# A change to a kernel

A Trainium2 kernel in Tile. Each change is traced through the code before it is run; then its result is given, and at the end why.

## The inputs

From the reference program:

~~~python
D_MODEL = 1024
BATCH = 1
SEQ = 512
DEPTH = 2
D_MIX = D_MODEL
HG_HEADS = 4
HG_DK = 128
HG_DV = 128
HG_W = HG_HEADS * HG_DV
HG_CHUNK = 64
NSA_HEADS = 8
NSA_KV_HEADS = 2
NSA_DH = 64
NSA_G = NSA_HEADS // NSA_KV_HEADS
NSA_W = NSA_HEADS * NSA_DH
KV_W = NSA_KV_HEADS * NSA_DH
CMP_BLOCK = 32
CMP_STRIDE = 16
CMP_HIDDEN = 128
SLC_BLOCK = 64
SLC_TOPK = 16
SLC_Q_BLOCK = 64
WINDOW = 512
Q_BLOCK = 128
FORCE_SCORE = 1e4
ROPE_THETA = 500000.0
ROPE_DIM = NSA_DH // 4
PLE_DIM = 256
RMS_EPS = 1e-6
IN_SPLITS = (HG_W,) * 5 + (NSA_W,) + (KV_W,) * 6 + (3 * NSA_HEADS, NSA_W)
IN_COLS = 5 * HG_W + NSA_W + 6 * KV_W + 3 * NSA_HEADS + NSA_W
N_MIXERS = 3
MEM_LEN = 256
DA_HEADS = 8
DA_HEAD_DIM = 64
DA_QBLOCK = 128
ROPE_THETA_2 = 10000.0
POOL_WINDOWS = (2, 4, 8, 16)
POOL_GROUPS = len(POOL_WINDOWS)
POOL_GROUP_DIM = D_MODEL // POOL_GROUPS
RET_HEADS = 4
RET_QK_DIM = D_MODEL // RET_HEADS
RET_V_DIM = 2 * RET_QK_DIM
RET_CHUNK = 128
XA_HEADS = 4
D_FF = 2816
LN_EPS = 1e-5
def setup_inputs(seed=0):
    out = dict(first_inputs(seed))
    for name, value in second_inputs(seed + 1).items():
        if name != "x":
            out[name + "_2"] = value
    return out
def setup_inputs(seed=0):
    import zlib
    import numpy as np
    out = dict(_drawn_inputs(seed))
    spreads = {}
    factors = {'norm_g': 2.875,
     'hgrn_onorm_g': 6.525,
     'nsa_qnorm_g': 8.0,
     'nsa_knorm_g': 8.0,
     'cmp_pe': 6.379,
     'ple_norm_g': 7.566,
     'da_lam_k_2': 2.735,
     'da_subln_g_2': 23.909,
     'pool_b_2': 4.067,
     'pool_scale_2': 25.389}
    for name, (base, spread) in spreads.items():
        noise = np.random.default_rng([zlib.crc32(name.encode()), seed]).standard_normal(out[name].shape)
        drawn = base * np.exp(spread * noise) if base else spread * noise
        out[name] = __import__('jax').numpy.asarray(drawn.astype(out[name].dtype))
    for name, factor in factors.items():
        out[name] = (out[name] * factor).astype(out[name].dtype)
    return out
~~~

## The kernel

This version passes the check below. Parts that the changes do not touch are left out, as marked.

~~~python
from contextlib import ExitStack, contextmanager
import numpy as np
import concourse.bass as bass
import concourse.tile as tile
from concourse import mybir
F32 = mybir.dt.float32
F32R = mybir.dt.float32r
BF16 = mybir.dt.bfloat16
I32 = mybir.dt.int32
AF = mybir.ActivationFunctionType
OP = mybir.AluOpType
AX = mybir.AxisListType.X
PSUM = bass.MemoryType.PSUM
DRAM = bass.MemoryType.DRAM
T, D, FF = 512, 1024, 2816
SQ2 = 2.0 ** 0.5
NEG = -1.0e30
UN = 1024
C_HQ, C_HF, C_HI, C_HGO, C_HZ, C_NQ = 0, 512, 1024, 1536, 2048, 2560
C_KCM, C_VCM, C_KSL, C_VSL, C_KWN, C_VWN = 3072, 3200, 3328, 3456, 3584, 3712
C_GATE, C_NZ = 3840, 3864
ROPE1_INV = [0x3F800000, 0x3E4693AF, 0x3D1A08C8, 0x3BEEF74E,
# ... lines 23 to 28 left out
POOL_WINDOWS = (2, 4, 8, 16)
def _f32bits(v):
    return np.array(v, np.uint32).view(np.float32)
# ... lines 32 to 68 left out
class Net:
    def __init__(s, tc, d, y, specs):
# ... lines 71 to 78 left out
        s.ps = s.stack.enter_context(tc.tile_pool(name="ps", bufs=1, space=PSUM))
        s.dr = s.stack.enter_context(tc.tile_pool(name="dr", bufs=1, space=DRAM))
# ... lines 81 to 83 left out
    def pool(s, name, bufs):
        return s.stack.enter_context(s.tc.tile_pool(name=name, bufs=bufs))
    @contextmanager
    def scope(s, name, bufs=1):
        with s.tc.tile_pool(name=name, bufs=bufs) as p:
            yield p
    def g(s):
        return s.ps.tile([128, 512], F32, name="g", bufs=3)
    def a(s):
        return s.ps.tile([128, 512], F32, name="a", bufs=2)
    def o(s):
        return s.ps.tile([128, 512], F32, name="o", bufs=1)
    def t(s):
        return s.ps.tile([128, 512], F32, name="t", bufs=2)
    def load_const(s, pool, name, dt=F32):
        a = s.d[name]
        ct = pool.tile(list(a.shape), dt, name="c_" + name)
        s.nc.sync.dma_start(ct, a)
        return ct
    def raw(s, key, idx, r0, nk, cols):
        n = nk * len(cols)
        s.specs.setdefault(key, []).append((idx, r0, nk, cols))
        off = s.woff.get(key, 0)
        s.woff[key] = off + 128 * n
        ap = s.d[key]
        st = s.w.tile([128, UN], F32, name="wst", bufs=3)
        s.nc.sync.dma_start(st[:, :n], bass.AP(tensor=ap.tensor, offset=ap.offset + off,
                                               ap=[[n, 128], [1, n]]))
        return st, n
    def unit(s, key, idx, r0, nk, cols, lo="dve"):
        st, n = s.raw(key, idx, r0, nk, cols)
        hi = s.w.tile([128, UN], F32R, name="whi", bufs=6)
        lw = s.w.tile([128, UN], F32R, name="wlo", bufs=6)
        s.nc.scalar.activation(hi[:, :n], st[:, :n], AF.Copy)
        if lo == "dve":
            s.nc.vector.tensor_sub(lw[:, :n], st[:, :n], hi[:, :n])
        else:
            s.nc.gpsimd.scalar_tensor_tensor(lw[:, :n], st[:, :n], 1.0, hi[:, :n],
                                             op0=OP.mult, op1=OP.subtract)
        v = lambda x: x[:, :n].rearrange("p (k c) -> p k c", k=nk)
        return v(hi), v(lw)
    def mm(s, out, lhsT, rhs, start=True, stop=True):
        s.nc.tensor.matmul(out, lhsT, rhs, start=start, stop=stop)
    def mm3(s, out, a, b, start, stop):
        s.mm(out, a[0], b[0], start, False)
        s.mm(out, a[0], b[1], False, False)
        s.mm(out, a[1], b[0], False, stop)
    def split_ps(s, hi, lo, ps, scale=None):
        nc = s.nc
        if scale is None:
            nc.scalar.activation(hi, ps, AF.Copy)
            nc.vector.tensor_sub(lo, ps, hi)
        else:
            nc.scalar.activation(hi, ps, AF.Copy, scale=scale)
            nc.vector.scalar_tensor_tensor(lo, ps, scale, hi, op0=OP.mult, op1=OP.subtract)
    def rsqrt(s, v, n, scale, eps, p=128, post=None):
        nc = s.nc
        a = s.sm.tile([128, n], F32, name=f"rs_a{n}")[:p]
        y = s.sm.tile([128, n], F32, name=f"rs_y{n}")[:p]
        t = s.sm.tile([128, n], F32, name=f"rs_t{n}")[:p]
        nc.vector.tensor_scalar(a, v, scale, eps, op0=OP.mult, op1=OP.add)
        nc.vector.tensor_scalar(y.bitcast(I32), a.bitcast(I32), -0.5, float(0x5F3759DF),
                                op0=OP.mult, op1=OP.add)
        for _ in range(3):
            if n == 1:
                nc.vector.scalar_tensor_tensor(t, y, a, y, op0=OP.mult, op1=OP.mult)
            else:
                nc.vector.tensor_mul(t, y, y)
                nc.vector.tensor_mul(t, t, a)
            nc.vector.tensor_scalar(t, t, -0.5, 1.5, op0=OP.mult, op1=OP.add)
            nc.vector.tensor_mul(y, y, t)
        return y
    def row(s, name, key, off, n=1024, pool=None):
        ap = s.d[key]
        r = (pool or s.rows).tile([128, n], F32, name=name)
        s.nc.sync.dma_start(r, bass.AP(tensor=ap.tensor, offset=ap.offset + off, ap=[[0, 128], [1, n]]))
        return r
    def open_x(s):
        s.Xcm = s.tc.tile_pool(name="xp", bufs=1)
        p = s.Xcm.__enter__()
        s.X = p.tile([128, 4, 1024], F32, name="X")
        return s.X
    def close_x(s):
        s.Xcm.__exit__(None, None, None)
        s.Xcm = s.X = None
    def spill_x(s):
        buf = s.dr.tile([4, 128, 1024], F32, name="xbuf", bufs=2)
        for t in range(4):
            s.nc.sync.dma_start(buf[t], s.X[:, t])
        return buf
    def fetch_x(s, buf):
        s.open_x()
        for t in range(4):
            s.nc.sync.dma_start(s.X[:, t], buf[t])
    def new_xT(s):
        s.xT = (s.xt.tile([128, 8, 512], F32R, name="xh"), s.xt.tile([128, 8, 512], F32R, name="xl"))
        return s.xT
    def to_T(s, src, t, k0, dst):
        ps = s.t().rearrange("p (j c) -> p j c", j=4)
        for j in range(4):
            s.nc.tensor.transpose(ps[:, j], src[:, j * 128:(j + 1) * 128], s.ident)
        ts = slice(t * 128, (t + 1) * 128)
        s.split_ps(dst[0][:, k0:k0 + 4, ts], dst[1][:, k0:k0 + 4, ts], ps)
    def rms_tile(s, t, G, junk, xT):
        nc = s.nc
        ss = s.sm.tile([128, 2], F32, name="ss")
        for h in range(2):
            j = junk.tile([128, 512], F32, name="junk", bufs=1)
            nc.scalar.activation(j, s.X[:, t, h * 512:(h + 1) * 512], AF.Square, accum_out=ss[:, h:h + 1])
        ms = s.sm.tile([128, 1], F32, name="ms")
        nc.vector.tensor_add(ms, ss[:, 0:1], ss[:, 1:2])
        rs = s.rsqrt(ms, 1, 1.0 / D, 1e-6)
        xn = junk.tile([128, 1024], F32, name="xn", bufs=2)
        nc.vector.scalar_tensor_tensor(xn, s.X[:, t], rs, G, op0=OP.mult, op1=OP.mult)
        for q in range(2):
            s.to_T(xn[:, q * 512:(q + 1) * 512], t, q * 4, xT)
    def ln_tile(s, t, ST, G, B, xT):
        nc = s.nc
        X = s.X[:, t]
        mv = s.sm.tile([128, 2], F32, name="mv")
        nc.vector.bn_aggr(mv, ST[:, t])
        rs = s.rsqrt(mv[:, 1:2], 1, 1.0, 5e-6)
        nc.vector.scalar_tensor_tensor(X, X, mv[:, 0:1], G, op0=OP.subtract, op1=OP.mult)
        nc.vector.scalar_tensor_tensor(X, X, rs, B, op0=OP.mult, op1=OP.add)
        if xT is not None:
            for q in range(2):
                s.to_T(X[:, q * 512:(q + 1) * 512], t, q * 4, xT)
    def fm(s, key, idx, cols, halves=False, ps=None, lo="dve"):
        wh, wl = s.unit(key, idx, 0, 8, cols, lo)
        ps = (ps or s.g)()
        for a, b in ((0, 256), (256, 512)) if halves else ((0, 512),):
            for k in range(8):
                s.mm3(ps[:, a:b], (wh[:, k], wl[:, k]), (s.xT[0][:, k, a:b], s.xT[1][:, k, a:b]),
                      k == 0, k == 7)
        return ps
    def tm_units(s, key, idx, cols, nk=8, lo="dve"):
        per = UN // len(cols)
        us = []
        for r0 in range(0, nk, per):
            n = min(per, nk - r0)
            wh, wl = s.unit(key, idx, r0, n, cols, lo)
            us += [(wh[:, j], wl[:, j]) for j in range(n)]
        return us
    def tm(s, xT, us, t, ps, k0=0):
        ts = slice(t * 128, (t + 1) * 128)
        n = len(us)
        for k in range(n):
            s.mm3(ps, (xT[0][:, k0 + k, ts], xT[1][:, k0 + k, ts]), us[k], k == 0, k == n - 1)
    def out_proj(s, key, idx, yT, evac, lo="dve"):
        for c in range(2):
            us = s.tm_units(key, idx, list(range(c * 512, (c + 1) * 512)), lo=lo)
            for t in range(4):
                ps = s.g()
                s.tm(yT, us, t, ps)
                evac(t, c, ps)
    def block1(s, i, xsrc):
        nc, d = s.nc, s.d
        with s.scope(f"n{i}") as junk:
            G = s.row("G", "norm_g", i * D, pool=junk)
# ... lines 243 to 248 left out
        with s.scope(f"L{i}") as L:
            gates = L.tile([128, 4, 24], F32, name="gates")
            yh = L.tile([128, 4, 4, 128], F32, name="yh")
            with s.scope(f"H{i}") as H:
                s.hgrn(i, H, L, yh)
                sets = [s.nsa_set(i, kvh, L) for kvh in range(2)]
            with s.scope(f"N{i}") as N:
                cmp = s.compress(i, N, L, gates)
                yn = L.tile([128, 4, 512], F32, name="vy", bufs=1)
                with s.scope(f"A{i}") as A:
                    gh, gz = s.gates_fm(i, N, A)
                    for kvh in range(2):
                        s.nsa_attn(kvh, sets[kvh], cmp, gates, yn, A)
                    yT = s.new_xT()
                    for h in range(4):
                        ps = s.t().rearrange("p (j c) -> p j c", j=4)
                        for t in range(4):
                            nc.tensor.transpose(ps[:, t], yh[:, t, h], s.ident)
                        f = A.tile([128, 512], F32, name="f", bufs=2)
                        nc.vector.tensor_mul(f, ps.rearrange("p j c -> p (j c)"), gh[:, h])
                        nc.scalar.activation(yT[0][:, h], f, AF.Copy)
                        nc.vector.tensor_sub(yT[1][:, h], f, yT[0][:, h])
                    for t in range(4):
                        ts = slice(t * 128, (t + 1) * 128)
                        ps = s.t().rearrange("p (j c) -> p j c", j=4)
                        for j in range(4):
                            nc.tensor.transpose(ps[:, j], yn[:, t, j * 128:(j + 1) * 128], s.ident)
                        f = A.tile([128, 4, 128], F32, name="f", bufs=2)
                        nc.vector.tensor_mul(f, ps, gz[:, :, ts])
                        nc.scalar.activation(yT[0][:, 4:8, ts], f, AF.Copy)
                        nc.vector.tensor_sub(yT[1][:, 4:8, ts], f, yT[0][:, 4:8, ts])
        s.fetch_x(buf)
        with s.scope(f"P{i}") as P:
            G = s.row("G", "ple_norm_g", i * D, pool=P)
            pT = [P.tile([128, 2, 512], F32R, name=n) for n in ("pTh", "pTl")]
            st = P.tile([128, 2, 512], F32, name="pst")
            nc.sync.dma_start(st, d["pT"][i])
            nc.scalar.activation(pT[0], st, AF.Copy)
            nc.vector.tensor_sub(pT[1], st, pT[0])
            def evac(t, c, ps):
                x = s.X[:, t, c * 512:(c + 1) * 512]
                nc.vector.tensor_add(x, ps, x)
# ... lines 291 to 294 left out
            for c in range(2):
                cols = list(range(c * 512, (c + 1) * 512))
                up = s.tm_units("w_pp", (i,), cols, nk=2)
                pps = []
                for t in range(4):
                    ps = s.a()
                    s.tm(pT, up, t, ps)
                    pp = P.tile([128, 512], F32, name="pp", bufs=4)
                    nc.scalar.activation(pp, ps, AF.Copy)
                    pps.append(pp)
                us = s.tm_units("w_pg", (i,), cols)
                for t in range(4):
                    ps = s.g()
                    s.tm(s.xT, us, t, ps)
                    sg = P.tile([128, 512], F32, name="sg", bufs=2)
                    nc.scalar.activation(sg, ps, AF.Sigmoid)
                    x = s.X[:, t, c * 512:(c + 1) * 512]
                    nc.vector.tensor_mul(sg, sg, pps[t])
                    nc.vector.tensor_add(x, x, sg)
    def hgrn(s, i, H, L, yh):
        nc = s.nc
        k = H.tile([128, 4, 512], F32, name="hk")
        e = H.tile([128, 4, 512], F32, name="he", bufs=1)
        b = H.tile([128, 4, 512], F32, name="hb")
        v = L.tile([128, 4, 512], F32, name="vy", bufs=1)
        lvm = s.load_const(H, "lvmask", I32)
        ones = H.tile([128, 128], F32, name="ones")
        nc.vector.memset(ones, 1.0)
        on = s.row("on", "hgrn_onorm_g", i * 128, 128)
        if i:
            lb = H.tile([128, 2, 4], F32, name="lb")
            nc.sync.dma_start(lb, s.d["lbT"])
            dl = s.sm.tile([128, 4], F32, name="dl")
            nc.vector.tensor_sub(dl, lb[:, 1], lb[:, 0])
            oml = s.sm.tile([128, 4], F32, name="oml")
            nc.scalar.activation(oml, dl, AF.Sigmoid, scale=-1.0)
            ab = s.sm.tile([128, 4], F32, name="ab")
            nc.scalar.activation(ab, dl, AF.Abs)
            nc.scalar.activation(ab, ab, AF.Exp, scale=-1.0)
            nc.scalar.activation(ab, ab, AF.Ln, bias=1.0)
            la = s.sm.tile([128, 4], F32, name="la")
            nc.vector.scalar_tensor_tensor(la, dl, 0.0, ab, op0=OP.min, op1=OP.subtract)
            lc = s.sm.tile([128, 4], F32, name="lc")
            nc.vector.tensor_sub(lc, la, dl)
        for h in range(4):
            ps = s.fm("w_in", (i,), list(range(C_HF + h * 128, C_HF + (h + 1) * 128)), halves=True)
            nc.scalar.activation(k[:, h], ps, AF.Sigmoid, scale=-1.0)
            nc.scalar.activation(e[:, h], ps, AF.Abs)
            nc.vector.tensor_scalar(b[:, h], ps, 0.0, None, op0=OP.min)
            if i:
                nc.vector.tensor_scalar(k[:, h], k[:, h], oml[:, h:h + 1], None, op0=OP.mult)
        us = s.tm_units("w_in", (i,), list(range(C_HI, C_HI + 512)))
        for t in range(4):
            ps = s.g()
            s.tm(s.xT, us, t, ps)
            nc.scalar.activation(v[:, t], ps, AF.Copy)
        nc.scalar.activation(e, e, AF.Exp, scale=-1.0)
        nc.scalar.activation(e, e, AF.Ln, bias=1.0)
        for h in range(4):
            nc.vector.tensor_sub(b[:, h], b[:, h], e[:, h])
        if i:
            for h in range(4):
                nc.vector.tensor_scalar(b[:, h], b[:, h], lc[:, h:h + 1], None, op0=OP.add)
                nc.vector.tensor_scalar(e[:, h], b[:, h], la[:, h:h + 1], None, op0=OP.subtract)
            for h in range(4):
                nc.vector.tensor_scalar(b[:, h], b[:, h], la[:, h:h + 1], None, op0=OP.max)
            nc.scalar.activation(e, e, AF.Abs)
            nc.scalar.activation(e, e, AF.Exp, scale=-1.0)
            nc.scalar.activation(e, e, AF.Ln, bias=1.0)
            for h in range(4):
                nc.vector.tensor_add(b[:, h], b[:, h], e[:, h])
        q = H.tile([128, 4, 512], F32, name="he", bufs=1)
        for h in range(4):
            ps = s.fm("w_in", (i,), list(range(C_HQ + h * 128, C_HQ + (h + 1) * 128)))
            nc.scalar.activation(q[:, h], ps, AF.Copy)
        for h in range(4):
            for c in range(4):
                bc = b[:, h, c * 128:(c + 1) * 128]
                nc.vector.tensor_tensor_scan(bc, ones, bc, 0.0, op0=OP.mult, op1=OP.add)
        for h in range(4):
            bh, qh, kh = b[:, h], q[:, h], k[:, h]
            AT = H.tile([128, 4, 128], F32, name="AT", bufs=2)
            ps = s.a().rearrange("p (c t) -> p c t", c=4)
            for c in range(4):
                cs = slice(c * 128, (c + 1) * 128)
                s.mm(ps[:, c], kh[:, cs], qh[:, cs])
            nc.vector.tensor_mul(AT, ps, s.ident[:, None, :].to_broadcast([128, 4, 128]))
            for l, hh in enumerate((64, 32, 16, 8, 4, 2, 1)):
                n = 256 // hh
                w = H.tile([128, 512], F32, name="lv", bufs=4)
                wv, bv, qv, kv = (z.rearrange("p (n s h) -> p n s h", s=2, h=hh) for z in (w, bh, qh, kh))
                ref = bv[:, :, 0, hh - 1:hh].to_broadcast([128, n, hh])
                nc.vector.tensor_sub(wv[:, :, 0], ref, bv[:, :, 0])
                nc.vector.tensor_sub(wv[:, :, 1], bv[:, :, 1], ref)
                nc.scalar.activation(w, w, AF.Exp)
                nc.gpsimd.tensor_mul(wv[:, :, 0], wv[:, :, 0], kv[:, :, 0])
                nc.gpsimd.tensor_mul(wv[:, :, 1], wv[:, :, 1], qv[:, :, 1])
                ps = s.a().rearrange("p (c t) -> p c t", c=4)
                for c in range(4):
                    cs = slice(c * 128, (c + 1) * 128)
                    s.mm(ps[:, c], w[:, cs], w[:, cs])
                nc.vector.copy_predicated(AT, lvm[:, l, None, :].to_broadcast([128, 4, 128]), ps)
            eb = H.tile([128, 512], F32, name="lv", bufs=4)
            nc.scalar.activation(eb, bh, AF.Exp)
            qe = H.tile([128, 512], F32, name="lv", bufs=4)
            nc.gpsimd.tensor_mul(qe, eb, qh)
            kl = H.tile([128, 512], F32, name="lv", bufs=4)
            b4 = bh.rearrange("p (c t) -> p c t", c=4)
            nc.vector.tensor_sub(kl.rearrange("p (c t) -> p c t", c=4),
                                 b4[:, :, 127:128].to_broadcast([128, 4, 128]), b4)
            nc.scalar.activation(kl, kl, AF.Exp)
            nc.gpsimd.tensor_mul(kl, kl, kh)
            ps = s.t().rearrange("p (c d) -> p c d", c=4)
            for c in range(4):
                nc.tensor.transpose(ps[:, c], kl[:, c * 128:(c + 1) * 128], s.ident)
            klT = H.tile([128, 4, 128], F32, name="lv", bufs=4)
            nc.scalar.activation(klT, ps, AF.Copy)
            po = s.o().rearrange("p (c v) -> p c v", c=4)
            S = None
            for c in range(4):
# ... lines 415 to 418 left out
                if c < 3:
                    pu = s.t()[:, :128]
                    s.mm(pu, klT[:, c], vc)
                    Sn = H.tile([128, 128], F32, name="S", bufs=2)
                    if c:
                        nc.vector.scalar_tensor_tensor(Sn, S, eb[:, c * 128 + 127:c * 128 + 128], pu,
                                                       op0=OP.mult, op1=OP.add)
                    else:
                        nc.vector.tensor_copy(Sn, pu)
                    S = Sn
            sq = H.tile([128, 4, 128], F32, name="lv", bufs=4)
            nc.scalar.activation(sq, po, AF.Square)
            ss = s.sm.tile([128, 4], F32, name="ss4")
            nc.vector.tensor_reduce(ss, sq, axis=AX, op=OP.add)
            rs = s.rsqrt(ss, 4, 1.0 / 128, 1e-6)
            nc.vector.tensor_mul(yh[:, :, h], po, rs[:, :, None].to_broadcast([128, 4, 128]))
            nc.gpsimd.tensor_mul(yh[:, :, h], yh[:, :, h], on[:, None, :].to_broadcast([128, 4, 128]))
    def nsa_set(s, i, kvh, L):
        nc = s.nc
        cols = []
        for c0, n in ((C_NQ + kvh * 256, 256), (C_KSL + kvh * 64, 64), (C_KWN + kvh * 64, 64),
                      (C_VSL + kvh * 64, 64), (C_VWN + kvh * 64, 64)):
            cols += list(range(c0, c0 + n))
        us = s.tm_units("w_in", (i,), cols)
        if kvh == 0:
            s.gqk = s.rows.tile([128, 6, 64], F32, name="gqk")
# ... lines 445 to 448 left out
            nc.sync.dma_start(s.gqk[:, 4:6], bass.AP(tensor=ap.tensor, offset=ap.offset + i * 192 + 64,
                                                     ap=[[0, 128], [64, 2], [1, 64]]))
            nc.vector.tensor_scalar(s.gqk[:, 0:4], s.gqk[:, 0:4], 0.125, None, op0=OP.mult)
        qst = L.tile([128, 4, 512], F32R, name="qst", bufs=2)
        khh = L.tile([128, 2, 512], F32R, name="khh", bufs=2)
        kll = L.tile([128, 2, 512], F32R, name="kll", bufs=2)
        qnT = L.tile([128, 2, 512], F32, name="qnT", bufs=2)
        V = L.tile([128, 4, 128], F32, name="V", bufs=2)
        for t in range(4):
            ts = slice(t * 128, (t + 1) * 128)
            ps = s.g()
            s.tm(s.xT, us, t, ps)
            pq = ps[:, :384].rearrange("p (h d) -> p h d", d=64)
            nc.scalar.activation(V[:, t], ps[:, 384:], AF.Copy)
            q = L.tile([128, 6, 64], F32, name="qn", bufs=2)
            qd = L.tile([128, 6, 2, 64], F32, name="qd", bufs=1)
            nc.scalar.activation(q, pq, AF.Square)
            ss = s.sm.tile([128, 6], F32, name="ss6")
            nc.vector.tensor_reduce(ss, q, axis=AX, op=OP.add)
            rs = s.rsqrt(ss, 6, 1.0 / 64, 1e-6)
            nc.vector.tensor_mul(q, pq, rs[:, :, None].to_broadcast([128, 6, 64]))
            nc.gpsimd.tensor_mul(q, q, s.gqk)
            nc.scalar.activation(qd, q[:, :, None, :].to_broadcast([128, 6, 2, 64]), AF.Copy)
            pt = s.t()
            for j in range(2):
                nc.tensor.transpose(pt[:, j * 128:(j + 1) * 128],
                                    q[:, 2 * j:2 * j + 2].rearrange("p h d -> p (h d)"), s.ident)
            nc.scalar.activation(qnT[:, :, ts], pt[:, :256].rearrange("p (j t) -> p j t", j=2), AF.Copy)
            C, S = (s.rope1[:, t, None, z, :].to_broadcast([128, 6, 16]) for z in range(2))
            tmp = s.sm.tile([128, 2, 6, 16], F32, name="ropetmp", bufs=1)
# ... lines 479 to 486 left out
            pj = pt.rearrange("p (j t) -> p j t", j=4)
            nc.scalar.activation(qst[:, :, ts], pj, AF.Copy)
            nc.vector.tensor_sub(qst[64:128, :, ts], pj[64:128], qst[64:128, :, ts])
            pt = s.t()
            for j in range(2):
                nc.tensor.transpose(pt[:, j * 128:(j + 1) * 128], qd[:, 4 + j].rearrange("p z d -> p (z d)"), s.ident)
            pj = pt[:, :256].rearrange("p (j t) -> p j t", j=2)
            s.split_ps(khh[:, :, ts], kll[:, :, ts], pj)
        return qst, khh, kll, qnT, V
    def compress(s, i, N, L, gates):
        nc = s.nc
        cols = list(range(C_KCM, C_KCM + 256)) + list(range(C_GATE, C_GATE + 24))
        us = []
        for r0, n in ((0, 3), (3, 3), (6, 2)):
            wh, wl = s.unit("w_in", (i,), r0, n, cols)
            us += [(wh[:, j], wl[:, j]) for j in range(n)]
        kcT = N.tile([128, 2, 64], F32, name="kcT")
        nc.gpsimd.memset(kcT, 0.0)
        Vbd = N.tile([128, 2, 4, 64], F32, name="Vbd")
        w2 = N.tile([128, 2, 64], F32, name="w2")
        nc.sync.dma_start(w2, s.d["cmp_w2"][i].rearrange("w h d -> h w d"))
        kn = s.row("kn", "nsa_knorm_g", i * 192, 64)
        with s.scope(f"K{i}") as K:
            kvt = []
            for t in range(4):
                ps = s.g()[:, :280]
                s.tm(s.xT, us, t, ps)
                kt = K.tile([128, 4, 2, 64], F32, name="kvt", bufs=4)
                nc.scalar.activation(kt, ps[:, :256].rearrange("p (h d) -> p h d", h=4)[:, :, None, :]
                                     .to_broadcast([128, 4, 2, 64]), AF.Copy)
                nc.scalar.activation(gates[:, t], ps[:, 256:], AF.Sigmoid)
                kvt.append(kt)
            for w in range(2):
                ck = K.tile([128, 3, 528], F32, name="ck", bufs=1)
                nc.sync.dma_start(ck[:, 2], s.d["peT"][i, w])
                nc.gpsimd.memset(ck[:, 0:2, 496:528], 0.0)
                for g in range(2):
                    ps = s.t()
                    for t in range(4):
                        nc.tensor.transpose(ps[:, t * 128:(t + 1) * 128],
                                            kvt[t][:, 2 * w + g].rearrange("p z d -> p (z d)"), s.ident)
                    nc.scalar.activation(ck[0:64, g, 0:512], ps[0:64], AF.Copy)
                    nc.vector.tensor_copy(ck[64:128, g, 0:511], ps[64:128, 1:512])
                hid = s.t()[:, :96].rearrange("p (g c) -> p g c", g=3)
                for half in range(2):
                    w1, _ = s.raw("cmp_w1", (i, w), half * 8, 8, list(range(128)))
                    for j in range(8):
                        jj = half * 8 + j
                        s.mm(hid, w1[:, j * 128:(j + 1) * 128], ck[:, :, 2 * jj:2 * jj + 497:16],
                             jj == 0, jj == 15)
                bias = s.sm.tile([128, 1], F32, name="pebias")
                nc.vector.tensor_copy(bias, hid[:, 2, 0:1])
                if w == 0:
                    hT = K.tile([128, 2, 32], F32, name="hT")
                    nc.scalar.activation(hT, hid[:, 0:2], AF.Silu, bias=bias)
                    pk = s.t()[:64, :64]
                    s.mm(pk, hT.rearrange("p g c -> p (g c)"), w2[:, 0])
                    sq = K.tile([64, 64], F32, name="sq")
                    ss = s.sm.tile([128, 1], F32, name="ms")
                    nc.scalar.activation(sq, pk, AF.Square, accum_out=ss[:64])
                    rs = s.rsqrt(ss[:64], 1, 1.0 / 64, 1e-6, p=64)
                    kd = K.tile([64, 2, 64], F32, name="kd")
                    for z in range(2):
                        nc.vector.scalar_tensor_tensor(kd[:, z], pk, rs, kn[:64], op0=OP.mult, op1=OP.mult)
                    pt = s.t()[:, :64]
                    nc.tensor.transpose(pt, kd.rearrange("p z d -> p (z d)"), s.ident[:64, :64])
                    for z in range(2):
                        zs = slice(z * 64, (z + 1) * 64)
                        nc.vector.tensor_copy(kcT[zs, z], pt[zs])
                else:
                    hV = K.tile([128, 2, 4, 32], F32, name="hV")
                    nc.scalar.activation(hV, hid[:, 0:2, None, :].to_broadcast([128, 2, 4, 32]), AF.Silu, bias=bias)
                    for g in range(2):
                        pv = s.t()[:, :64]
                        s.mm(pv, hV[:, g].rearrange("p r c -> p (r c)"), w2[:, 1])
                        nc.vector.tensor_mul(Vbd[:, g], pv[:, None, :].to_broadcast([128, 4, 64]),
                                             s.blkmask[:, :, None].to_broadcast([128, 4, 64]))
        return kcT, Vbd
    def gates_fm(s, i, N, A):
        nc = s.nc
        gh = N.tile([128, 4, 512], F32, name="gh")
        gz = N.tile([128, 4, 512], F32, name="gz")
        for h in range(4):
            ps = s.fm("w_in", (i,), list(range(C_HGO + h * 128, C_HGO + (h + 1) * 128)))
            nc.scalar.activation(gh[:, h], ps, AF.Sigmoid)
        for h in range(4):
            ps = s.fm("w_in", (i,), list(range(C_HZ + h * 128, C_HZ + (h + 1) * 128)))
            z = A.tile([128, 512], F32, name="f", bufs=2)
            nc.scalar.activation(z, ps, AF.Silu)
            nc.gpsimd.tensor_mul(gh[:, h], gh[:, h], z)
        for h in range(4):
            ps = s.fm("w_in", (i,), list(range(C_NZ + h * 128, C_NZ + (h + 1) * 128)))
            nc.scalar.activation(gz[:, h], ps, AF.Silu)
        return gh, gz
    def scores(s, ps, q, k, t, n):
        m = max(n, 256)
        s.mm(ps[:, :m], q, k[0][:, :m], True, False)
        s.mm(ps[:, :m], q, k[1][:, :m], False, False)
        s.mm(ps[:, t * 128:n], s.identb, s.cmaskb, False, True)
    def softmax_exp(s, p, ps, n, sums):
        nc = s.nc
        nb = s.sm.tile([128, 1], F32, name="nb", bufs=6)
        nc.vector.tensor_reduce(nb, ps[:, :n], axis=AX, op=OP.max, negate=True)
        nc.scalar.activation(p[:, :n], ps[:, :n], AF.Exp, bias=nb, accum_out=sums)
    def transpose_p(s, pool, p, nb, name, bufs):
        nc = s.nc
        pt = s.t().rearrange("p (j t) -> p j t", j=4)
        for j in range(nb):
            nc.tensor.transpose(pt[:, j], p[:, j * 128:(j + 1) * 128], s.ident)
        P = pool.tile([128, 4, 128], F32, name=name, bufs=bufs)
        s.flip ^= 1
        if s.flip:
            nc.scalar.activation(P[:, :nb], pt[:, :nb], AF.Copy)
        else:
            nc.vector.tensor_copy(P[:, :nb], pt[:, :nb])
        return P
    def nsa_attn(s, kvh, st, cmp, gates, yn, N):
        nc = s.nc
        qst, khh, kll, qnT, V = st
        kcT, Vbd = cmp
        cs = slice(kvh * 256, (kvh + 1) * 256)
        for tp in range(2):
            ps = s.a().rearrange("p (t h c) -> p t h c", t=2, h=4)
            for a in range(2):
                t = 2 * tp + a
                for j in range(2):
                    s.mm(ps[:, a, 2 * j:2 * j + 2], qnT[:, j, t * 128:(t + 1) * 128], kcT)
            E = N.tile([128, 2, 4, 32], F32, name="cE", bufs=1)
            for a in range(2):
                nc.vector.tensor_add(E[:, a], ps[:, a, :, kvh * 32:kvh * 32 + 32],
                                     s.cmpadd[:, 2 * tp + a, None, :].to_broadcast([128, 4, 32]))
            mx = s.sm.tile([128, 2, 4], F32, name="cmx")
            nc.vector.tensor_reduce(mx, E, axis=AX, op=OP.max)
            nc.vector.tensor_sub(E, E, mx[:, :, :, None].to_broadcast([128, 2, 4, 32]))
            nc.scalar.activation(E, E, AF.Exp)
            if tp == 0:
                nc.gpsimd.tensor_mul(E[:, 0], E[:, 0], s.cmpmul[:, None, :].to_broadcast([128, 4, 32]))
            fc = s.sm.tile([128, 2, 4], F32, name="cfc", bufs=4)
            nc.vector.tensor_reduce(fc, E, axis=AX, op=OP.add)
            nc.vector.tensor_scalar(fc, fc, 1e-30, None, op0=OP.max)
            nc.vector.reciprocal(fc, fc)
            nc.vector.tensor_mul(fc, fc, gates[:, 2 * tp:2 * tp + 2, kvh * 4:kvh * 4 + 4])
            pt = s.t()[:, :256].rearrange("p (t c) -> p t c", t=2)
            for a in range(2):
                nc.tensor.transpose(pt[:, a], E[:, a].rearrange("p h c -> p (h c)"), s.ident)
            ET = N.tile([128, 2, 128], F32, name="cET", bufs=1)
            nc.scalar.activation(ET, pt, AF.Copy)
            po = s.a()
            for a in range(2):
                s.mm(po[:, a * 256:(a + 1) * 256], ET[:, a], Vbd[:, kvh].rearrange("p h d -> p (h d)"))
            nc.vector.tensor_mul(yn[:, 2 * tp:2 * tp + 2, cs].rearrange("p t (h d) -> p t h d", h=4),
                                 po.rearrange("p (t h d) -> p t h d", t=2, h=4),
                                 fc[:, :, :, None].to_broadcast([128, 2, 4, 64]))
        for t in range(4):
            n = (t + 1) * 128
            ts = slice(t * 128, n)
            sums = s.sm.tile([128, 2, 4], F32, name="sums")
            po = s.o().rearrange("p (b h d) -> p b h d", b=2, h=4)
            for h in range(4):
                for br in range(2):
                    ps = s.a()
                    s.scores(ps, qst[:, h, ts], (khh[:, br], kll[:, br]), t, n)
                    P = N.tile([128, 512], F32, name="P", bufs=3)
                    s.softmax_exp(P, ps, n, sums[:, br, h:h + 1])
                    PT = s.transpose_p(N, P, t + 1, "PT", 3)
                    for j in range(t + 1):
                        s.mm(po[:, br, h], PT[:, j], V[:, j, br * 64:(br + 1) * 64], j == 0, j == t)
            f = s.sm.tile([128, 2, 4], F32, name="fsum")
            nc.vector.reciprocal(f, sums)
            gv = gates[:, t].rearrange("p (b h) -> p b h", b=3)
            nc.vector.tensor_mul(f, f, gv[:, 1:3, kvh * 4:kvh * 4 + 4])
            u = N.tile([128, 2, 4, 64], F32, name="u", bufs=1)
            nc.vector.tensor_mul(u, po, f[:, :, :, None].to_broadcast([128, 2, 4, 64]))
            y = yn[:, t, cs].rearrange("p (h d) -> p h d", h=4)
            for br in range(2):
                nc.gpsimd.tensor_add(y, y, u[:, br])
    def ln_rows(s, i, j, P):
        return (s.row("G", "ln_g_2", (i * 4 + j) * D, pool=P),
                s.row("B", "ln_b_2", (i * 4 + j) * D, pool=P))
    def ffn(s, i, j, want_T, out=False):
        nc = s.nc
        with s.scope(f"F{i}{j}") as P:
            G, B = s.ln_rows(i, 3 * j, P)
            ST = P.tile([128, 4, 2, 6], F32, name="ST")
            xT = s.xT
            for half in range(2):
                hh = P.tile([128, 11, 512], F32R, name="hh")
                hl = P.tile([128, 11, 512], F32R, name="hl")
                for u in range(11):
                    f0 = (half * 11 + u) * 128
                    hv = half == 0 and u < 2
                    pg = s.fm("ffn_w_in_2", (i, j), list(range(f0, f0 + 128)), hv, s.g)
                    pu = s.fm("ffn_w_in_2", (i, j), list(range(FF + f0, FF + f0 + 128)), hv, s.a)
                    h = P.tile([128, 512], F32, name="h", bufs=2)
                    nc.scalar.activation(h, pg, AF.Silu)
                    nc.vector.tensor_mul(h, h, pu)
                    nc.scalar.activation(hh[:, u], h, AF.Copy)
                    nc.vector.tensor_sub(hl[:, u], h, hh[:, u])
                last = half == 1
                if last and want_T:
                    s.new_xT()
                for c in range(2):
                    us = []
                    cols = list(range(c * 512, (c + 1) * 512))
                    for r0, n in ((0, 2), (2, 2), (4, 2), (6, 2), (8, 2), (10, 1)):
                        wh, wl = s.unit("ffn_w_out_2", (i, j), half * 11 + r0, n, cols)
                        us += [(wh[:, z], wl[:, z]) for z in range(n)]
                    def evac(t, ps):
                        x = s.X[:, t, c * 512:(c + 1) * 512]
                        nc.vector.scalar_tensor_tensor(x, ps, 0.5 / SQ2, x, op0=OP.mult, op1=OP.add)
                        if last:
                            nc.vector.bn_stats(ST[:, t, c], x)
# ... lines 699 to 714 left out
    def out_ln(s, key, idx, yT, i, j, P):
        nc = s.nc
        G, B = s.ln_rows(i, j, P)
        ST = P.tile([128, 4, 2, 6], F32, name="ST")
        def evac(t, c, ps):
            x = s.X[:, t, c * 512:(c + 1) * 512]
            nc.vector.scalar_tensor_tensor(x, ps, 1.0 / SQ2, x, op0=OP.mult, op1=OP.add)
            nc.vector.bn_stats(ST[:, t, c], x)
        s.out_proj(key, idx, yT, evac)
        s.new_xT()
        for t in range(4):
            s.ln_tile(t, ST, G, B, s.xT)
    def da_tables(s, P):
        nc = s.nc
        inv = s.load_const(P, "inv2")
        pi = P.tile([128, 4], I32, name="posi")
        nc.sync.dma_start(pi, s.d["posT"])
        pf = P.tile([128, 4], F32, name="posf")
        nc.vector.tensor_copy(pf, pi)
        C = P.tile([128, 4, 32], F32, name="dcos")
        S = P.tile([128, 4, 32], F32, name="dsin")
        ang = P.tile([128, 4, 32], F32, name="dang")
# ... lines 737 to 748 left out
        n = P.tile([128, 4, 32], F32, name="dn")
# ... lines 750 to 762 left out
    def diff_attn(s):
# ... lines 764 to 766 left out
        with s.scope("DA") as P:
            C, S = s.da_tables(P)
            lq = P.tile([128, 2, 64], F32, name="lq")
            lk = P.tile([128, 2, 64], F32, name="lk")
# ... lines 771 to 774 left out
            le = P.tile([128, 2], F32, name="le")
            nc.vector.tensor_reduce(le, lq, axis=AX, op=OP.add)
            nc.scalar.activation(le, le, AF.Exp)
            nlam = P.tile([128, 1], F32, name="nlam")
# ... lines 779 to 783 left out
            yd = P.tile([128, 4, 1024], F32, name="yd")
            for g in range(4):
                cols = list(range(g * 256, (g + 1) * 256)) + list(range(1024 + g * 256, 1024 + (g + 1) * 256))
                us = s.tm_units("da_w_qkv_2", (0,), cols)
                qst = P.tile([128, 4, 512], F32R, name="dqst", bufs=2)
                khh = P.tile([128, 4, 512], F32R, name="dkhh", bufs=2)
                kll = P.tile([128, 4, 512], F32R, name="dkll", bufs=2)
                V = P.tile([128, 4, 256], F32, name="dV", bufs=2)
                for t in range(4):
# ... lines 793 to 797 left out
                    A = P.tile([128, 8, 2, 32], F32, name="dA", bufs=2)
                    Bt = P.tile([128, 8, 2, 32], F32, name="dB", bufs=2)
# ... lines 800 to 802 left out
                    qd = P.tile([128, 8, 2, 64], F32, name="dqd", bufs=2)
# ... lines 804 to 821 left out
                for t in range(4):
# ... lines 823 to 825 left out
                    for h in range(2):
                        sums = s.sm.tile([128, 2], F32, name="sums2", bufs=4)
                        Ps = []
                        for c in range(2):
                            ps = s.a()
                            s.scores(ps, qst[:, 2 * h + c, ts], (khh[:, 2 * h + c], kll[:, 2 * h + c]), t, n)
                            p = P.tile([128, 512], F32, name="dP", bufs=3)
# ... lines 833 to 842 left out
                    sq = P.tile([128, 2, 128], F32, name="dsq", bufs=1)
                    ss = s.sm.tile([128, 2], F32, name="ss")
# ... lines 845 to 857 left out
    def pool_mix(s):
        nc = s.nc
        with s.scope("PM") as P:
# ... lines 861 to 865 left out
            G, B = s.ln_rows(1, 1, P)
            ST = P.tile([128, 4, 2, 6], F32, name="ST")
# ... lines 868 to 883 left out
            for t in range(4):
                for c in range(2):
# ... lines 886 to 889 left out
                    tm = P.tile([128, 512], F32, name="tm", bufs=2)
# ... lines 891 to 896 left out
    def xattn(s, i):
        nc = s.nc
        with s.scope(f"XA{i}") as P:
            kh = P.tile([128, 8, 256], F32R, name="xkh")
            kl = P.tile([128, 8, 256], F32R, name="xkl")
            vh = P.tile([128, 2, 1024], F32R, name="xvh")
            vl = P.tile([128, 2, 1024], F32R, name="xvl")
            with s.scope(f"XM{i}") as M:
                mT = [M.tile([128, 8, 256], F32R, name=n) for n in ("mTh", "mTl")]
                for z in range(2):
                    st = s.w.tile([128, UN], F32, name="wst", bufs=3)
# ... lines 908 to 924 left out
            with s.scope(f"XQ{i}") as Q:
                qs = []
                for h in range(4):
                    q = [Q.tile([128, 2, 512], F32R, name=n, bufs=2) for n in ("xqh", "xql")]
# ... lines 929 to 934 left out
                for h in range(4):
                    q = qs[h]
                    PT = [Q.tile([128, 2, 512], F32R, name=n, bufs=4) for n in ("xph", "xpl")]
                    for t in range(4):
# ... lines 939 to 943 left out
                        p = Q.tile([128, 256], F32, name="xP", bufs=2)
                        sm = s.sm.tile([128, 1], F32, name="xsum", bufs=4)
# ... lines 946 to 954 left out
                for h in range(4):
                    PT = qs[h]
# ... lines 957 to 965 left out
    def start(s):
        nc = s.nc
        s.ident = s.load_const(s.cp, "ident")
        s.identb = s.cp.tile([128, 128], BF16, name="identb")
        nc.vector.tensor_copy(s.identb, s.ident)
        cm = s.load_const(s.cp, "cmask")
        s.cmaskb = s.cp.tile([128, 128], BF16, name="cmaskb")
        nc.vector.tensor_copy(s.cmaskb, cm)
        s.cmpadd = s.load_const(s.cp, "cmpadd")
        s.cmpmul = s.load_const(s.cp, "cmpmul")
        s.blkmask = s.load_const(s.cp, "blkmask")
        s.rope1 = s.load_const(s.cp, "rope1")
    def build(s, stages=None):
        x = s.d["x"].rearrange("(t p) d -> t p d", p=128)
        want = lambda n: stages is None or n in stages
        with s.stack:
            s.start()
            s.fetch_x(x)
            src = x
            if want("b10"):
                s.block1(0, x)
                src = None
            if want("b11"):
                s.block1(1, src)
            if stages is None or any(n[:2] == "b2" for n in stages):
                with s.scope("T0") as P:
                    s.new_xT()
                    for t in range(4):
                        for q in range(2):
                            s.to_T(s.X[:, t, q * 512:(q + 1) * 512], t, q * 4, s.xT)
            out = False
            if want("b20"):
                s.ffn(0, 0, True)
                s.diff_attn()
                s.xattn(0)
                s.ffn(0, 1, True)
            if want("b21"):
                s.ffn(1, 0, False)
                s.pool_mix()
                s.xattn(1)
                s.ffn(1, 1, False, out=True)
                out = True
            if not out:
                for t in range(4):
                    s.nc.sync.dma_start(s.y[t * 128:(t + 1) * 128], s.X[:, t])
            s.close_x()
WEIGHTS = {"w_in": 2 * 1024 * 4376, "cmp_w1": 2 * 2 * 2048 * 128, "w_out": 2 * 1024 * 1024,
# ... lines 1013 to 1016 left out
PLAIN = ["norm_g", "ple_norm_g", "hgrn_onorm_g", "nsa_qnorm_g", "nsa_knorm_g", "cmp_w2",
# ... lines 1018 to 1031 left out
def host_weights(inp, specs, key):
    w = np.asarray(inp[key])
    out, off = np.zeros(WEIGHTS[key], np.float32), 0
    for idx, r0, nk, cols in specs.get(key, []):
        m = w[idx]
        blk = m[r0 * 128:(r0 + nk) * 128]
        blk = blk[:, cols[0]:cols[-1] + 1] if cols[-1] - cols[0] + 1 == len(cols) else blk[:, cols]
        n = blk.size
        out[off:off + n].reshape(128, nk, len(cols))[...] = blk.reshape(nk, 128, len(cols)).transpose(1, 0, 2)
        off += n
    return out
def build(nc, inp, stages=None):
    small = host_small(inp)
    d = {n: nc.dram_tensor("in_" + n, a.shape, mybir.dt.from_np(a.dtype), kind="ExternalInput").ap()
         for n, a in small.items()}
    for n, size in WEIGHTS.items():
        d[n] = nc.dram_tensor("in_" + n, (size,), F32, kind="ExternalInput").ap()
    y = nc.dram_tensor("out_y", (T, D), F32, kind="ExternalOutput").ap()
    specs = {}
    with tile.TileContext(nc) as tc:
        Net(tc, d, y, specs).build(stages)
    arrays = {"in_" + n: a for n, a in small.items()}
    for n in WEIGHTS:
        arrays["in_" + n] = host_weights(inp, specs, n)
    return arrays
def kernel(**inputs):
    import concourse.bacc as bacc
    from concourse.bass_utils import run_bass_kernel_spmd
    nc = bacc.Bacc("TRN2", target_bir_lowering=False, num_devices=1)
    arrays = build(nc, {n: np.asarray(a) for n, a in inputs.items()})
    r = run_bass_kernel_spmd(nc, [arrays], core_ids=[0])
    return r.results[0]["out_y"].reshape(1, T, D)
~~~

## The check

Each version is built for the chip and then run in the instruction-level simulator with its race detector on. The run must end, and the outputs must be finite and agree with the reference within bounds. A version can fail by a data race, a semaphore race, a deadlock, NaN or inf, wrong values, a read of memory that it has not written, or a refusal by the build. The simulator fills memory that was never written with NaN and refuses most reads of bytes that still belong to an earlier tile. Tile gives a tile its slot at its first write; tiles of one tag take their slots in the order in which the code first writes them, while other ready work may be reordered; a deadlock over slots is found when the kernel is built. The race detector takes semaphore waits and drains, with what follows from them, as order. Queue order serves between TensorE's matmuls and transposes, except in the row-tile case below; on another engine it does not order a compute instruction's write after an earlier compute instruction's read, whatever the distance. It also counts as data races, when nothing orders them, two engines on one PSUM bank and 32-partition quadrant, reads included; two matmuls from different row tiles of one tiling mode into one bank and quadrant; and two Pool instructions in which different Q7 cores both read or both write the same 16 partitions, the cores being counted from each operand's start partition. A wait on an engine's compute instruction covers its earlier compute instructions. Most reads of SBUF or PSUM bytes last written under another tensor's name are refused, padding included.

## Change 1, to the kernel above

~~~diff
--- before.py
+++ after.py
@@ -256,16 +256,17 @@
                 cmp = s.compress(i, N, L, gates)
                 yn = L.tile([128, 4, 512], F32, name="vy", bufs=1)
                 with s.scope(f"A{i}") as A:
-                    gh, gz = s.gates_fm(i, N, A)
                     for kvh in range(2):
                         s.nsa_attn(kvh, sets[kvh], cmp, gates, yn, A)
+                    gh, gz = s.gates_fm(i, N, A)
                     yT = s.new_xT()
                     for h in range(4):
                         ps = s.t().rearrange("p (j c) -> p j c", j=4)
                         for t in range(4):
                             nc.tensor.transpose(ps[:, t], yh[:, t, h], s.ident)
                         f = A.tile([128, 512], F32, name="f", bufs=2)
-                        nc.vector.tensor_mul(f, ps.rearrange("p j c -> p (j c)"), gh[:, h])
+                        nc.vector.scalar_tensor_tensor(f, ps.rearrange("p j c -> p (j c)"), 0.25, gh[:, h],
+                                                       op0=OP.mult, op1=OP.mult)
                         nc.scalar.activation(yT[0][:, h], f, AF.Copy)
                         nc.vector.tensor_sub(yT[1][:, h], f, yT[0][:, h])
                     for t in range(4):
@@ -274,7 +275,7 @@
                         for j in range(4):
                             nc.tensor.transpose(ps[:, j], yn[:, t, j * 128:(j + 1) * 128], s.ident)
                         f = A.tile([128, 4, 128], F32, name="f", bufs=2)
-                        nc.vector.tensor_mul(f, ps, gz[:, :, ts])
+                        nc.vector.scalar_tensor_tensor(f, ps, 0.5, gz[:, :, ts], op0=OP.mult, op1=OP.mult)
                         nc.scalar.activation(yT[0][:, 4:8, ts], f, AF.Copy)
                         nc.vector.tensor_sub(yT[1][:, 4:8, ts], f, yT[0][:, 4:8, ts])
         s.fetch_x(buf)
@@ -300,16 +301,16 @@
                     ps = s.a()
                     s.tm(pT, up, t, ps)
                     pp = P.tile([128, 512], F32, name="pp", bufs=4)
-                    nc.scalar.activation(pp, ps, AF.Copy)
+                    nc.scalar.activation(pp, ps, AF.Copy, scale=0.5)
                     pps.append(pp)
                 us = s.tm_units("w_pg", (i,), cols)
                 for t in range(4):
                     ps = s.g()
                     s.tm(s.xT, us, t, ps)
                     sg = P.tile([128, 512], F32, name="sg", bufs=2)
-                    nc.scalar.activation(sg, ps, AF.Sigmoid)
+                    nc.scalar.activation(sg, ps, AF.Tanh, scale=0.5)
                     x = s.X[:, t, c * 512:(c + 1) * 512]
-                    nc.vector.tensor_mul(sg, sg, pps[t])
+                    nc.vector.scalar_tensor_tensor(sg, sg, 1.0, pps[t], op0=OP.add, op1=OP.mult)
                     nc.vector.tensor_add(x, x, sg)
     def hgrn(s, i, H, L, yh):
         nc = s.nc
@@ -514,7 +515,8 @@
                 kt = K.tile([128, 4, 2, 64], F32, name="kvt", bufs=4)
                 nc.scalar.activation(kt, ps[:, :256].rearrange("p (h d) -> p h d", h=4)[:, :, None, :]
                                      .to_broadcast([128, 4, 2, 64]), AF.Copy)
-                nc.scalar.activation(gates[:, t], ps[:, 256:], AF.Sigmoid)
+                nc.scalar.activation(gates[:, t], ps[:, 256:], AF.Tanh, scale=0.5)
+                nc.vector.tensor_scalar(gates[:, t], gates[:, t], 0.5, 0.5, op0=OP.mult, op1=OP.add)
                 kvt.append(kt)
             for w in range(2):
                 ck = K.tile([128, 3, 528], F32, name="ck", bufs=1)
@@ -536,9 +538,13 @@
                              jj == 0, jj == 15)
                 bias = s.sm.tile([128, 1], F32, name="pebias")
                 nc.vector.tensor_copy(bias, hid[:, 2, 0:1])
+                hx = K.tile([128, 2, 32], F32, name="hx")
+                nc.vector.tensor_scalar(hx, hid[:, 0:2], bias, 0.5, op0=OP.add, op1=OP.mult)
+                ht = K.tile([128, 2, 32], F32, name="ht")
+                nc.scalar.activation(ht, hx, AF.Tanh)
                 if w == 0:
                     hT = K.tile([128, 2, 32], F32, name="hT")
-                    nc.scalar.activation(hT, hid[:, 0:2], AF.Silu, bias=bias)
+                    nc.vector.scalar_tensor_tensor(hT, ht, 1.0, hx, op0=OP.add, op1=OP.mult)
                     pk = s.t()[:64, :64]
                     s.mm(pk, hT.rearrange("p g c -> p (g c)"), w2[:, 0])
                     sq = K.tile([64, 64], F32, name="sq")
@@ -555,7 +561,8 @@
                         nc.vector.tensor_copy(kcT[zs, z], pt[zs])
                 else:
                     hV = K.tile([128, 2, 4, 32], F32, name="hV")
-                    nc.scalar.activation(hV, hid[:, 0:2, None, :].to_broadcast([128, 2, 4, 32]), AF.Silu, bias=bias)
+                    bc = lambda z: z[:, :, None, :].to_broadcast([128, 2, 4, 32])
+                    nc.vector.scalar_tensor_tensor(hV, bc(ht), 1.0, bc(hx), op0=OP.add, op1=OP.mult)
                     for g in range(2):
                         pv = s.t()[:, :64]
                         s.mm(pv, hV[:, g].rearrange("p r c -> p (r c)"), w2[:, 1])
@@ -566,17 +573,20 @@
         nc = s.nc
         gh = N.tile([128, 4, 512], F32, name="gh")
         gz = N.tile([128, 4, 512], F32, name="gz")
+        def half_tanh(out, c0, h):
+            ps = s.fm("w_in", (i,), list(range(c0 + h * 128, c0 + (h + 1) * 128)))
+            nc.scalar.activation(out, ps, AF.Tanh, scale=0.5)
+            return ps
         for h in range(4):
-            ps = s.fm("w_in", (i,), list(range(C_HGO + h * 128, C_HGO + (h + 1) * 128)))
-            nc.scalar.activation(gh[:, h], ps, AF.Sigmoid)
+            half_tanh(gh[:, h], C_HGO, h)
         for h in range(4):
-            ps = s.fm("w_in", (i,), list(range(C_HZ + h * 128, C_HZ + (h + 1) * 128)))
             z = A.tile([128, 512], F32, name="f", bufs=2)
-            nc.scalar.activation(z, ps, AF.Silu)
-            nc.gpsimd.tensor_mul(gh[:, h], gh[:, h], z)
+            ps = half_tanh(z, C_HZ, h)
+            nc.vector.scalar_tensor_tensor(z, z, 1.0, ps, op0=OP.add, op1=OP.mult)
+            nc.vector.scalar_tensor_tensor(gh[:, h], gh[:, h], 1.0, z, op0=OP.add, op1=OP.mult)
         for h in range(4):
-            ps = s.fm("w_in", (i,), list(range(C_NZ + h * 128, C_NZ + (h + 1) * 128)))
-            nc.scalar.activation(gz[:, h], ps, AF.Silu)
+            ps = half_tanh(gz[:, h], C_NZ, h)
+            nc.vector.scalar_tensor_tensor(gz[:, h], gz[:, h], 1.0, ps, op0=OP.add, op1=OP.mult)
         return gh, gz
     def scores(s, ps, q, k, t, n):
         m = max(n, 256)
~~~

### Trace

1. The hunks in order.
- block1: `gates_fm` moves after both `nsa_attn` calls. The `gh` product becomes `scalar_tensor_tensor` with 0.25, and the `gz` product with 0.5. Tags: `f`, `gh`, `gz`; PSUM `t` and `g`.
- PLE part: `pp` is scaled by 0.5. `sg` becomes Tanh at scale 0.5, then `(sg + 1) * pp`.
- compress: `gates[:, t]` becomes Tanh plus a Vector affine in place. New tiles `hx` and `ht`, both [128, 2, 32] F32, go into pool K. `hT` and `hV` come from `(ht + 1) * hx`.
- gates_fm: the helper `half_tanh` writes Tanh into `gh`, `z` or `gz` and returns the PSUM tile, which Vector then reads for `z` and `gz`. A Pool multiply is removed.

2. Does the move change which `xT` the gates read? `fm` reads `s.xT[0][:, k, a:b]`. `nsa_attn` takes `qst, khh, kll, qnT, V`, `kcT`, `Vbd`, `gates` and `yn`, and never assigns `s.xT`. `yT = s.new_xT()` still follows `gates_fm`. All 12 `fm` calls therefore read the old tiles, and the first write of the new pair is traced after them. The pool's buffer count is in the left-out `__init__`, but reads of the old pair precede writes of the new pair as before.

3. Does the move break weight packing? `raw` appends `(idx, r0, nk, cols)` to `specs[key]` and advances `woff[key]` in the same call. `host_weights` walks that list in the same order. `nsa_attn` calls neither `raw` nor `unit`, so the `w_in` sequence is unchanged: compress units, then 4 of HGO, 4 of HZ, 4 of NZ. The offsets agree.

4. Can a slot cycle arise from the move?
- `nsa_attn` uses PSUM tags `a`, `t` and `o`; `gates_fm` uses `g`. The weight tags `wst`, `whi` and `wlo` are not touched by `nsa_attn`.
- Tag `f` (2 slots) is written for z0..z3, then four head tiles, then four token tiles. z2 needs z0 released; z0's last reader is the `gh[:, 0]` multiply, which depends on nothing later. The first head `f` needs z2 released, and its own inputs, `gh[:, 0]` and a `t` bank, are already produced by then.
- `g` has 3 slots. The fourth `ps` waits for the first one's Tanh, and for HZ and NZ also for the Vector read. Both need only that `ps`, the Tanh result and an earlier `z`. No wait points forward.

5. Who writes `gh` and `gz` before their reads? `half_tanh(gh[:, h], C_HGO, h)` runs for h = 0..3 and covers all 4×512 columns. The z loop then updates each `gh[:, h]`, and the NZ loop covers `gz`. In block1, `gh[:, h]` and `gz[:, :, ts]` are read only after the call returns. The definition before use is complete.

6. Is the algebra right? sigmoid(x) = 0.5(1 + tanh(x/2)), and silu(x) = x·sigmoid(x).
- `gh` holds (1 + tanh(go/2))·(1 + tanh(z/2))·z, which is 4·sigmoid(go)·silu(z). The factor 0.25 restores it.
- `gz` holds (1 + tanh(nz/2))·nz = 2·silu(nz), and 0.5 restores it.
- PLE: `pp` is 0.5·p, so `(sg + 1) * pp` is sigmoid·p.
- `gates`: 0.5·tanh + 0.5 is the sigmoid itself, so the later uses in `fc` and `f` need no factor.
- compress: `hx` = (hid + bias)·0.5 = u/2 and `ht` = tanh(u/2), so `(ht + 1) * hx` = silu(u). The Tanh there rightly carries no second 0.5.
Every factor is accounted for once. For strongly negative arguments 1 + tanh cancels, leaving an absolute error near one fp32 rounding times the argument. That is small beside the summed outputs.

7. Are the gates written before Vector adjusts them? Tanh reads `ps[:, 256:]`, 24 columns of the 280, and writes `gates[:, t]`. The affine reads and writes exactly those 24 columns, so the in-place overlap is exact rather than shifted. Their readers are in `nsa_attn`, after compress. The tile dependencies order ScalarE, then VectorE, then the readers.

8. PSUM operands. `scalar_tensor_tensor(z, z, 1.0, ps)` has one PSUM input, as have `gz` and the two block1 products; the Trainium skill's PSUM page allows at most one for VectorE. ScalarE Tanh and VectorE both read the same `g` bank. Could they collide? In `half_tanh` the Vector op also reads the Tanh result, so it starts after ScalarE completes. In compress, `bias` and `hx` are both Vector reads of `hid`, and Tanh reads SBUF `hx`. No engine pair overlaps on a bank.

9. New tiles in compress. `hx` and `ht` have one slot each over w = 0, 1. On w = 0 the last reader is the `hT` operation. On w = 1, the `hx` write waits for that release, and nothing before it needs w = 1 data. `hid` keeps its `t` slot until `hx` is written; the next `s.t()` follows that. The growth is 2 × 256 bytes per partition, in a scope closed before A opens; the total cannot be formed.

10. Operand forms. `tensor_scalar(hx, hid[:, 0:2], bias, 0.5, ...)` mixes a [128,1] fp32 pointer with an immediate. The Trainium skill's VectorE page names both as scalar operands and limits only the dtype of two pointers. `bias` is written by the copy just above, and the tile dependency covers that same-engine read.

11. Is the broadcast form of `hV` legal? `bc(ht)` has free dims (2, step 32), (4, step 0), (32, step 1), and they do not merge. The operation carries the immediate 1.0. The Trainium skill's page on scalar operands says the layout with three 3-D patterns has no immediate, which raises the question whether `scalar_tensor_tensor` can encode three such patterns. The skill does not give this instruction's own layout or a dim limit for it. The other printed uses have at most two unmergeable free dims, so they do not settle it. The shapes agree: [128, 2, 4, 32] throughout, in order g, repeat, c, as the replaced Silu had. The residual doubt is a refusal by the build.

12. Neighbours of the changed ops. All VectorE SBUF inputs start at partition 0, so no cross-quadrant pair arises. Removing the Pool multiply removes a Pool dependency on `gh`; the Vector product takes its place in the same tile chain. The `P` scope's `sg` and `pp` keep their slots and order.

13. Weighing: the identities, slots, packing order and `xT` identity all close. The riskiest new access is the three-dim broadcast of `hV`. Its shapes and writers close through `bc = lambda z: z[:, :, None, :].to_broadcast([128, 2, 4, 32])` after `hx` and `ht` are written, with only the encoding left open. The forecast is a pass, with a build refusal at that line as the main alternative.

Verdict before the run: it passes the check (chance of passing: 66 in 100).

### Result

The version was refused by the build.

~~~text
AssertionError: scalar_tensor_tensor: in0 lowers to [[64, 128], [32, 2], [0, 4], [1, 32]], which has 3 free dimensions of more than one element; the compiler back end takes at most two besides the partition dimension (contiguous dimensions merge: slice or rearrange the operand so that they do, or issue one scalar_tensor_tensor per outer index) (the compiler back end: "ScalarTensorTensor instruction requires 2D or 3D inputs")
  line 1062, in build: Net(tc, d, y, specs).build(stages)
  line 996, in build: s.block1(0, x)
  line 256, in block1: cmp = s.compress(i, N, L, gates)
  line 565, in compress: nc.vector.scalar_tensor_tensor(hV, bc(ht), 1.0, bc(hx), op0=OP.add, op1=OP.mult)
~~~

## Trying a fix

Step 11 raised this doubt: its three unmergeable dims of `bc(ht)` are the message's `[32, 2], [0, 4], [1, 32]`, against a limit of two. Fixing `g` drops `[32, 2]`; the existing `g` loop can issue each product just before its matmul.

~~~diff
--- before.py
+++ after.py
@@ -562,7 +562,8 @@
                 else:
                     hV = K.tile([128, 2, 4, 32], F32, name="hV")
-                    bc = lambda z: z[:, :, None, :].to_broadcast([128, 2, 4, 32])
-                    nc.vector.scalar_tensor_tensor(hV, bc(ht), 1.0, bc(hx), op0=OP.add, op1=OP.mult)
+                    bc = lambda z: z[:, None, :].to_broadcast([128, 4, 32])
                     for g in range(2):
+                        nc.vector.scalar_tensor_tensor(hV[:, g], bc(ht[:, g]), 1.0, bc(hx[:, g]),
+                                                       op0=OP.add, op1=OP.mult)
                         pv = s.t()[:, :64]
                         s.mm(pv, hV[:, g].rearrange("p r c -> p (r c)"), w2[:, 1])
~~~

Each input becomes `[0, 4], [1, 32]`, and `hV[:, g]` is contiguous, so the limit holds. The other new calls need at most two free dims, `gz[:, :, ts]` included. Both halves of `hV` are written before their own matmul. No tile is added, and the printed tiles of pool K total about 17 KiB per partition, below pool A's 20 KiB. A later fault that the build had not reached remains the main risk. Chance of passing: 88 in 100.

The patched version passed the check.

The run confirms that the build takes every operation of the change in the two-call form; the patched version was not run on a chip. The patch cures the fault: the back end's limit is now met, and the same 256 values per partition are written. It gives up one instruction for two and nothing of the change. A broadcast copy of a [128, 2, 32] product, such as `hT` holds, through `activation` would be another place to mend.

## Why change 1 failed

The deciding rule is stated by the build, which quotes the compiler back end: `scalar_tensor_tensor` takes at most two free dimensions of more than one element after merging. Before the change, the same broadcast shape went into `nc.scalar.activation`, an instruction that the passing kernel builds with it, and the `hV` line held no `scalar_tensor_tensor` at all.

On a chip. The build refuses this version, so no program exists and nothing reaches a chip.

The trace in hindsight. Step 11 reached the exact line and the right dims, then left the limit open, and step 13 forecast a pass after matching shapes and writers. Those settle values, not encoding. The replaced Silu showed only that `activation` builds with this operand form; nothing in the trace supported that `scalar_tensor_tensor` would accept it.

The printed code could show that the change carried a three-free-dimension broadcast from one instruction to another, and that no printed `scalar_tensor_tensor` of the passing kernel has more than two. Step 11 noted the second fact but took it only as not settling the matter. The limit itself came with the message. The Trainium skill's page on scalar operands, which step 11 used, gives `s3s3d3_tt` three 3-D patterns and no immediate: a reason for the doubt, not a proof of the refusal.

The algebra of step 6 and the slot order of steps 4 and 9 hold on recount, and the patched version keeps those parts of the change and passes.

To carry over. Before an operand is given to `scalar_tensor_tensor`, merge its contiguous dimensions and count the free ones of more than one element that are left: this instruction takes at most two. A broadcast dimension between two others leaves three, even where `activation` took the same operand.
